# A change to a kernel

A Trainium2 kernel in raw Bass. Each change is traced through the code before it is run; then its result is given, and at the end why.

## The inputs

From the reference program:

~~~python
D_MODEL = 1024
BATCH = 1
SEQ = 1024
DEPTH = 2
DEC_BATCH = 1
DEC_SEQ = 32
PAST_LEN = 512
CHUNK = 64
ROPE_THETA = 10000.0
EPS = 1e-6
NEG_BIG = -1e30
LB_FLOOR = 1e-20
H_A = 6
DA = 32
DV_A = 64
H_B = 5
D_B = 64
H_I = 4
D_I = 64
TOPK_MAX = 256
H_C = 5
DK_C = 64
DV_C = 64
MIX = H_A * DV_A + H_B * D_B + H_C * DV_C
D_FF = 2816
CONV_W = 3
QB_A = 128
QB_B = CHUNK
IN_SIZES = (H_A * 2 * DA, H_A * 2 * DA, H_A * DV_A,
            H_B * D_B, H_B * D_B, H_B * D_B,
            H_I * D_I, D_I, H_I,
            H_C * DK_C, H_C * DK_C, H_C * DV_C, H_C * DV_C)
W_IN = int(sum(IN_SIZES))
IN_OFFSETS = tuple(int(o) for o in np.cumsum(IN_SIZES)[:-1])
kernel_name = "hymba_style_diff_dsa_hgrn2_streaming_step"
F32 = jnp.float32
_drawn_inputs = setup_inputs
def setup_inputs(seed: int = 0) -> dict:
    key = jax.random.key(seed)
    ks = jax.random.split(key, 25)
    def nrm(k, shape, scale):
        return scale * jax.random.normal(k, shape, F32)
    return {
        "x_prompt": nrm(ks[0], (BATCH, SEQ, D_MODEL), 1.0),
        "x_sample": nrm(ks[1], (DEC_BATCH, DEC_SEQ, D_MODEL), 1.0),
        "cache_a_k": nrm(ks[2], (DEPTH, DEC_BATCH, PAST_LEN, H_A, 2 * DA), 1.0),
        "cache_a_v": nrm(ks[3], (DEPTH, DEC_BATCH, PAST_LEN, H_A, DV_A), 1.0),
        "cache_b_k": nrm(ks[4], (DEPTH, DEC_BATCH, PAST_LEN, H_B, D_B), 1.0),
        "cache_b_v": nrm(ks[5], (DEPTH, DEC_BATCH, PAST_LEN, H_B, D_B), 1.0),
        "cache_b_kidx": nrm(ks[6], (DEPTH, DEC_BATCH, PAST_LEN, D_I), 1.0),
        "state_c": nrm(ks[7], (DEPTH, DEC_BATCH, H_C, DK_C, DV_C), 0.3),
        "state_ffn_conv": nrm(ks[8], (DEPTH, DEC_BATCH, CONV_W - 1, D_FF), 1.0),
        "norm1": 1.0 + nrm(ks[9], (DEPTH, D_MODEL), 0.02),
        "w_in": nrm(ks[10], (DEPTH, D_MODEL, W_IN), D_MODEL ** -0.5),
        "lam_q1": nrm(ks[11], (DEPTH, DA), 0.1),
        "lam_k1": nrm(ks[12], (DEPTH, DA), 0.1),
        "lam_q2": nrm(ks[13], (DEPTH, DA), 0.1),
        "lam_k2": nrm(ks[14], (DEPTH, DA), 0.1),
        "a_norm": 1.0 + nrm(ks[15], (DEPTH, DV_A), 0.02),
        "c_lower": nrm(ks[16], (DEPTH, H_C * DK_C), 0.1),
        "c_norm": 1.0 + nrm(ks[17], (DEPTH, DV_C), 0.02),
        "w_out": nrm(ks[18], (DEPTH, MIX, D_MODEL), 0.5 * MIX ** -0.5),
        "norm2": 1.0 + nrm(ks[19], (DEPTH, D_MODEL), 0.02),
        "ffn_up": nrm(ks[20], (DEPTH, D_MODEL, 2 * D_FF), D_MODEL ** -0.5),
        "ffn_conv_w": nrm(ks[21], (DEPTH, CONV_W, D_FF), CONV_W ** -0.5),
        "ffn_conv_b": nrm(ks[22], (DEPTH, D_FF), 0.01),
        "ffn_down": nrm(ks[23], (DEPTH, D_FF, D_MODEL), 0.5 * D_FF ** -0.5),
        "final_norm": 1.0 + nrm(ks[24], (D_MODEL,), 0.02),
    }
def setup_inputs(seed=0):
    import zlib
    import numpy as np
    out = dict(_drawn_inputs(seed))
    spreads = {}
    factors = {'state_c': 3.891,
     'lam_q2': 3.852,
     'lam_k2': 5.946,
     'a_norm': 7.896,
     'c_norm': 24.656,
     'norm2': 2.79,
     'ffn_conv_b': 8.0,
     'final_norm': 8.109,
     'cache_b_k': 2.905}
    for name, (base, spread) in spreads.items():
        noise = np.random.default_rng([zlib.crc32(name.encode()), seed]).standard_normal(out[name].shape)
        drawn = base * np.exp(spread * noise) if base else spread * noise
        out[name] = jnp.asarray(drawn.astype(out[name].dtype))
    for name, factor in factors.items():
        out[name] = (out[name] * factor).astype(out[name].dtype)
    return out
~~~

## The kernel

This version passes the check below. Parts that the changes do not touch are left out, as marked.

~~~python
import concourse.bass as bass
from concourse import mybir
from collections import namedtuple
from contextlib import ExitStack
F32 = mybir.dt.float32
ALU = mybir.AluOpType
ACT = mybir.ActivationFunctionType
AX = mybir.AxisListType.X
P = 128
L, DM, TP, TS, PAST = 2, 1024, 1024, 32, 512
T = TP + TS
KD = DM // P
HA, HB, HC, HI, D = 6, 5, 5, 4, 64
DFF = 2816
NF = DFF // P
EPS = 1e-6
NEG = -1e30
SENTINEL = -3e38
TOP_P, TOP_S = 256, (PAST + TS) // 4
HALF = TP // 2
C0 = (0, HALF + TS)
W = (HALF + TS, HALF)
GRP = (((0, 272), (272, 272)), ((0, 256), (256, 256)))
GMAX = 272
WMAX = 544
Unit = namedtuple("Unit", "slot col w nk key vt bias prompt")
UNITS = ([], [])
# ... lines 28 to 35 left out
NBIAS = 3328
R_IQ, R_IK, R_BQ, R_BK, R_CQ, R_CF, R_CG, R_IW, R_AQ, R_AK = 0, 256, 320, 640, 960, 1280, 1600, 1984, 2048, 2432
NPT = 22
FT = [(g, p, x) for g, ps in (("b", (0, 1, 3, 2)), ("a", (0, 1, 2))) for p in ps for x in range(2)]
FT += [("c", p, 0) for p in range(8)]
BUNDLES = []
# ... lines 42 to 44 left out
NB = len(BUNDLES)
BUNDLE_OF = [BUNDLES.index((g, p)) for g, p, x in FT]
ROPED = 7
C_AV, C_BV, C_CI, WN = 0, 384, 704, 1024
NCH, CW = 4, 256
SECTIONS = (("b", 8, (1, 2)), ("a", 14, (0,)), ("c", NPT, (3,)))
P_N1, P_N2, P_CONV, P_HIST, P_AG, P_CG, P_LI, PCOLS = 0, 8, 16, 104, 148, 149, 150, 152
LEVELS = (64, 32, 16, 8, 4, 2)
NL = 5
PARTS = ((0, 6), (6, 12), (12, 17), (17, 22))
HSLOTS = 8
NW, WSLOT, NRES, NTO = 3, 2048, 2, 2
SUM = KD - 2
QW, KW, VW = WMAX, 1056, 9 * P
Turn = namedtuple("Turn", "kind l h n p j g0 ng q")
TURNS, TILES, STAGE = [], [], {}
def _turn(kind, l, h, n=0, p=0, j=0, ng=1, load=None):
    g0 = TURNS[-1].g0 + TURNS[-1].ng if TURNS else 0
    if load is not None and load not in TILES[-NW:]:
        TILES.append(load)
    q = len(TILES) - 1 - TILES[::-1].index(load) if load is not None else -1
    TURNS.append(Turn(kind, l, h, n, p, j, g0, ng, q))
def _norm(l, h, which, j, direct=0):
    _turn("nsq", l, h, which, direct, j)
    _turn("nsc", l, h, which, direct, j, ng=0)
# ... lines 70 to 83 left out
def _added(kind, l, h, p, norm):
    for j in range(2):
        for n in range(KD):
            _turn(kind, l, h, n, p, j, load=(kind, l, h, n, p))
            if (n, j) == (2, 1):
                _norm(*norm, 0)
# ... lines 90 to 104 left out
def _finish(h):
    _norm(L, h, 2, 1)
    _turn("y", L, h, ng=0)
def _stage(name, make, *args):
    a = len(TURNS)
    make(*args)
    STAGE[name] = (a, len(TURNS))
# ... lines 112 to 115 left out
NG = TURNS[-1].g0 + TURNS[-1].ng
TILE_DONE = [max(t.g0 + t.ng for t in TURNS if t.q == q) for q in range(len(TILES))]
NORMS = [k for k, t in enumerate(TURNS) if t.kind == "nsq"]
PROJS = [(0, 0), (0, 1), (1, 0), (1, 1)]
LAST = {(t.kind, t.l, t.h, t.n, t.p): k for k, t in enumerate(TURNS)}
T_TURN = {(t.l, t.h, t.p, t.n): i for i, t in enumerate([t for t in TURNS if t.kind == "t"])}
ADDS = {k: i for i, k in enumerate([k for k, t in enumerate(TURNS) if t.kind in ("wo", "dn")])}
T_COUNT = {m: sum(1 for t in TURNS if t.kind == "t" and PROJS.index((t.l, t.h)) <= m) for m in range(4)}
def section_end(m, g):
    l, h = PROJS[m]
    return LAST["t", l, h, UNITS[h][-1].slot, [x for x in SECTIONS if x[0] == g][0][2][-1]] + 1
T_SECTION = {(m, g): sum(1 for t in TURNS[:section_end(m, g)] if t.kind == "t") for m in range(4) for g in "abc"}
B_SECTION = {g: max(r for r, x in enumerate(BUNDLES) if x[0] == g) for g in "abc"}
def groups_done(name):
    t = TURNS[STAGE[name][1] - 1]
    return t.g0 + t.ng
def stored(m, r):
    n = 0
    for i in range(m * NB + r + 1):
        if i % 2 == (m * NB + r) % 2:
            g, p = BUNDLES[i % NB]
            n += 1 if g == "c" else 3 if (g, p) == ("b", 3) else 2
    return 16 * n
Item = namedtuple("Item", "g pair hh unit first last")
HEADS = {"a": HA, "b": HB, "c": HC}
TILE_OF = {"a": (0, 1, 2), "c": (3, 4, 5), "b": (6, 7, 5)}
def _items(h):
    out = []
    for g in "ba":
        for pair in range(3):
            first, nh = len(out), min(2, HEADS[g] - 2 * pair)
            if g == "b":
                out += [Item(g, pair, hh, u, first, hh == nh - 1) for u in UNITS[h] for hh in range(nh)]
            else:
                out += [Item(g, pair, hh, u, first, True) for hh in range(nh) for u in UNITS[h]]
    return out
def half_of(it):
    return 1 if (it.g, it.pair) == ("b", 2) else it.hh
ITEMS = [_items(m % 2) for m in range(4)]
MAPS = {"a": 2, "b": 1}
I0, M0, G0, CB0, IV0 = [], [], [], [], []
# ... lines 157 to 169 left out
def kv_loads(m, j):
    if j >= 6:
        return 4 if m % 2 == 0 else 3
    return 7 if m % 2 == 0 else 5
def kv_loaded(m, j):
    jj = m * 9 + j
    return 16 * sum(kv_loads(i // 9, i % 9) for i in range(jj + 1) if i % 2 == jj % 2)
PICKS = [[u for u in UNITS[h] if u.nk > 2 * P] for h in range(2)]
ROUNDS = [[(TOP_P if u.prompt else TOP_S) // 8 for u in PICKS[h]] for h in range(2)]
BURST = 2
def _pick_steps(h):
    out = [("load", 0, 0), ("dots", 0, 0)]
    for y, r in enumerate(ROUNDS[h]):
        out += [("near", y, 0), ("far", y, 0)]
        n = -(-r // BURST)
        out += [("pick", y, z) for z in range(n)]
    return out
PICK_STEPS = [_pick_steps(h) for h in range(2)]
IX_LOADS = [7 + len(PICKS[0]), 5 + len(PICKS[1])]
CSTEPS = 10
MSTEPS = 4
HEAD_NORMS = ((("a", 0),), (("a", 1), ("c", 0)), (("a", 2), ("c", 1)), (("c", 2),))
NORM_PAIRS = [x for part in HEAD_NORMS for x in part]
NPAIR = len(NORM_PAIRS)
def pair_norm(m, g, pair):
    return NPAIR * m + NORM_PAIRS.index((g, pair))
def pair_norm_before(m, g, pair):
    if pair:
        return pair_norm(m, g, pair - 1) + 1
    return pair_norm(m - 1, g, 2) + 1 if m else 0
def turn_time(t):
    wide = GRP[t.h][t.j][1] / 1000
    if t.kind in ("y", "nsc"):
        return 0
    if t.kind == "nsq":
        return 4 if t.p else 2
    return 3 if t.kind == "t" else 13.3 * wide * (5.5 / 8 if t.kind == "dn" else 1)
# ... lines 207 to 234 left out
LAG = 6
def step_groups(m):
    items = ITEMS[m]
    firsts = sorted({it.first for it in items})
    out = ["b"]
    for s in range(len(items) + 3):
        g = items[min(s, len(items) - 1)].g
        if s - 3 in firsts and s > 3:
            g = max(g, "bac"[(firsts.index(s - 3) + 1) // 3], key="bac".index)
        out.append(g)
    return out
# ... lines 246 to 249 left out
        for i, (pe, act, dve, wait) in enumerate(step_times(kind, m)):
# ... lines 251 to 271 left out
def turns_of(*names):
    return [i for n in names for i in range(*STAGE[n])]
LEAD = 22
_first, _last = turns_of("P00", "P01"), turns_of("P11", "F10", "Y0")
STEPS = [(kind, m) for m in range(4) for kind in "XBCM"]
PLAN = "".join((
# ... lines 278 to 283 left out
class Lane:
    def __init__(self, eng):
        self.eng, self.passed = eng, {}
    def wait_ge(self, sem, n):
        if n > self.passed.get(id(sem), 0):
            self.passed[id(sem)] = n
            self.eng.wait_ge(sem, n)
class Chain:
    def __init__(self, lane, sem):
        self.lane, self.sem, self.n = lane, sem, 0
    def __call__(self, ins):
        self.n += 1
        ins.then_inc(self.sem, 1)
        self.lane.wait_ge(self.sem, self.n)
PROJ_BEFORE = (1, 2, 3, 3)
WO_DONE = [max(t.g0 + t.ng for t in TURNS if t.kind == "wo" and (t.l, t.h) == PROJS[m]) for m in range(4)]
DN_DONE = {(m, p): max(t.g0 + t.ng for t in TURNS if t.kind == "dn" and (t.l, t.h) == PROJS[m] and t.p == p)
           for m in range(4) for p in range(len(PARTS))}
def build(nc, io):
    ctx = ExitStack()
    with ctx:
        def sb(name, shape):
            return ctx.enter_context(nc.sbuf_tensor(name, shape, F32))
        def sem(name):
            return ctx.enter_context(nc.semaphore(name))
        ident, mean, hmean = sb("ident", [P, P]), sb("mean", [P, P]), sb("hmean", [P, P])
        lmask, bmask = sb("lmask", [P, NL, 32]), sb("bmask", [P, 4, 32])
# ... lines 311 to 324 left out
        stout, carry = sb("stout", [P, 2, 3, D]), sb("carry", [P, 3, D])
        bias = sb("bias", [P, NBIAS])
        heads = sb("heads", [P, 4, WMAX])
        kv = sb("kv", [P, 2, QW + KW + VW])
        scr = sb("scr", [P, 5120])
        PS = ctx.enter_context(nc.psum_tensor("PS", [P, 8, 512], F32))
        projT, projN = io["projT"], io["projN"]
# ... lines 332 to 338 left out
        zb = work_d[:, 6536:7082]
        s_const, s_mean = sem("s_const"), sem("s_mean")
        s_x = [[sem(f"s_x{h}{k}") for k in range(KD)] for h in range(2)]
        s_pre_exp, s_pre_sum, s_set = sem("s_pre_exp"), sem("s_pre_sum"), sem("s_set")
        s_w = [sem(f"s_w{i}") for i in range(NW)]
        s_mm, s_ea, s_res = sem("s_mm"), sem("s_ea"), sem("s_res")
        s_sq, s_acc, s_xn = sem("s_sq"), sem("s_acc"), sem("s_xn")
        s_tab, s_roped = sem("s_tab"), sem("s_roped")
        s_st = [sem("s_st0"), sem("s_st1")]
        s_to = [sem(f"s_to{i}") for i in range(NTO)]
        s_conv, s_th, s_h, s_tail, s_y = sem("s_conv"), sem("s_th"), sem("s_h"), sem("s_tail"), sem("s_y")
        d_self, d_own = sem("d_self"), sem("d_own")
        x_in, x_dots, x_relu, x_acc, x_bias = sem("x_in"), sem("x_dots"), sem("x_relu"), sem("x_acc"), sem("x_bias")
        s_kv = [sem("s_kv0"), sem("s_kv1")]
        s_sc, s_ng, s_ex, s_cb, s_iv = sem("s_sc"), sem("s_ng"), sem("s_ex"), sem("s_cb"), sem("s_iv")
        s_tr, s_pc, s_pv, s_o = sem("s_tr"), sem("s_pc"), sem("s_pv"), sem("s_o")
        c_s0, c_eg, c_x, c_ln, c_b = sem("c_s0"), sem("c_eg"), sem("c_x"), sem("c_ln"), sem("c_b")
        c_d, c_e, c_m, c_tk, c_kt = sem("c_d"), sem("c_e"), sem("c_m"), sem("c_tk"), sem("c_kt")
        c_su, c_st, c_pr, c_at, c_bk = sem("c_su"), sem("c_st"), sem("c_pr"), sem("c_at"), sem("c_bk")
        c_o, c_out, c_so = sem("c_o"), sem("c_out"), sem("c_so")
        m_in, m_sq, m_mn, m_ln = sem("m_in"), sem("m_sq"), sem("m_mn"), sem("m_ln")
        m_ri, m_th, s_ct = sem("m_ri"), sem("m_th"), sem("s_ct")
        def q_of(j):
            return kv[:, j % 2, 0:QW]
        def k_of(j):
            return kv[:, j % 2, QW:QW + KW]
        def v_of(j):
            return kv[:, j % 2, QW + KW:].rearrange("p (i c) -> p i c", c=P)
        def wtile(q, i, width=P):
            return wring[:, q % NW, i * width:(i + 1) * width]
        def weights_in(pe, q):
            pe.wait_ge(s_w[q % NW], 16 * (q // NW + 1))
        def dbank(g):
            return 6 + g % 2
        def bank_free(pe, g):
            pe.wait_ge(s_ea, max(0, g - 1))
        def xcols(h, c, cw):
            return slice(C0[h] + c, C0[h] + c + cw)
        def cols_of(t):
            if t.kind == "t":
                return UNITS[t.h][t.n].col, UNITS[t.h][t.n].col + UNITS[t.h][t.n].w
            return GRP[t.h][t.j][0], sum(GRP[t.h][t.j])
        def norms_before(k):
            return sum(1 for i in NORMS if i < k)
        def norm_of(k):
            t = TURNS[k]
            return max(i for i, z in enumerate(NORMS) if z < k and TURNS[z].h == t.h and (t.kind in ("t", "y") or TURNS[z].j == t.j))
        def last_user(k):
            a, b = cols_of(TURNS[k])
            return max([x.g0 + x.ng for x in TURNS[:k] if x.kind in ("f", "t", "a", "g") and cols_of(x)[0] < b and cols_of(x)[1] > a] + [0])
        def bbank(s, u):
            return 2 * (s % 2) if u.nk > 512 else s % 4
        def abank(s, u, x):
            return 2 * x if u.nk > 512 else 2 * (s % 2) + x
# ... lines 393 to 395 left out
        def pair_rows(g, pair):
            return D * min(2, HEADS[g] - 2 * pair)
        def square_of(kk, c, cw):
            return heads[:, kk // 2, GMAX * (kk % 2):GMAX * (kk % 2) + cw]
        def idx_views(h):
            nk = 544 if h == 0 else TP
            w, kw = W[h], KW if h == 0 else TP
            a = 2 * w
            b = a + kw
            c = b + 2 * nk
            return (scr[:, 0:a].rearrange("p (r t) -> p r t", r=2), scr[:, a:b],
                    scr[:, b:c].rearrange("p (r t) -> p r t", r=2), scr[:, c:c + nk])
        def soft(s, m):
            return scr[:, (2 * (s % 2) + m) * 1024:(2 * (s % 2) + m + 1) * 1024]
        pt = scr[:, 4096:5120].rearrange("p (i c) -> p i c", c=P)
        pt2 = scr[:, 3072:4096].rearrange("p (i c) -> p i c", c=P)
        def pt_of(it):
            return pt2 if it.g == "b" and it.hh else pt
        xl = scr[:, 0:3264].rearrange("p (i t) -> p i t", i=6)
        eb = scr[:, 3264:4352].rearrange("p (i t) -> p i t", i=2)
        bcum = scr[:, 4352:4896]
        md = scr[:, 3264:3904].rearrange("p (t c) -> p t c", t=4)
        ad = scr[:, 3904:4032].rearrange("p (t c) -> p t c", t=4)
        mds = scr[:, 4032:4192]
        qe, kd = bias[:, 0:544], bias[:, 544:1088]
        at_ = bias[:, 1088:2112].rearrange("p (h t c) -> p h t c", h=2, t=4)
        kdT = bias[:, 2112:2752].rearrange("p (t c) -> p t c", c=P)
        st = bias[:, 2752:3072].rearrange("p (t c) -> p t c", c=D)
        ats = bias[:, 3072:3136].rearrange("p (h c) -> p h c", h=2)
        cs0 = bias[:, 3136:3328].rearrange("p (g c) -> p g c", g=3)
        def sync_program(sp):
            sp.eng.dma_start(mean[:], io["mean"]).then_inc(s_mean, 16)
            for k in range(KD):
                sp.eng.dma_start(xT[:, k, 0:W[0]], io["xT"][k * P:(k + 1) * P, 0:W[0]]).then_inc(s_x[0][k], 16)
            def load_rest():
                for t, name in ((par, "params"), (fgain, "fgain"), (clow, "clow"), (ident, "ident"), (lmask, "lmask"), (bmask, "bmask"),
                                (hmean, "hmean")):
                    sp.eng.dma_start(t[:], io[name]).then_inc(s_const, 16)
                sp.eng.dma_start(scr[:, 0:256].rearrange("p (l c) -> p l c", l=L), io["lam"]).then_inc(s_const, 16)
                for k in range(KD):
                    sp.eng.dma_start(xT[:, k, C0[1]:T], io["xT"][k * P:(k + 1) * P, C0[1]:T]).then_inc(s_x[1][k], 16)
            def load_tile(q):
                kind, l, h, n, p = TILES[q]
                if q >= NW:
                    sp.wait_ge(s_mm, TILE_DONE[q - NW])
                if kind == "dn":
                    a, b = PARTS[p]
                    src = io["wd"][l, n, :, a * P:b * P]
                else:
                    src = {"f": lambda: io["wf"][l, n], "t": lambda: io["wn"][l, p], "wo": lambda: io["wo"][l, n],
                           "u": lambda: io["wu"][l, n]}[kind]()
                sp.eng.dma_start(wring[:, q % NW, 0:src.shape[1]], src).then_inc(s_w[q % NW], 16)
            def store_bundle(m, l, h, r):
                g, p = BUNDLES[r]
                s = (m * NB + r) % 2
                cols = slice(C0[h], C0[h] + W[h])
                if g == "c":
                    sp.wait_ge(s_ea, TURNS[LAST["f", l, h, 2 * ROPED + p, 0]].g0 + 1)
# ... lines 454 to 464 left out
            def store_rows(l, h, p, slot):
                i = T_TURN[l, h, p, slot]
                u = UNITS[h][slot]
                k = next(k for k, t in enumerate(TURNS) if (t.kind, t.l, t.h, t.p, t.n) == ("t", l, h, p, slot))
                sp.wait_ge(s_ea, TURNS[k].g0 + 1)
                r0 = C0[h] + u.col
                sp.eng.dma_start(projN[l, r0:r0 + u.w, p * CW:(p + 1) * CW], tout[:u.w, i % NTO, :]).then_inc(s_to[i % NTO], 16)
# ... lines 472 to 504 left out
            for i in range(NTO):
                sp.wait_ge(s_to[i], 16 * len([x for x in T_TURN.values() if x % NTO == i]))
            sp.wait_ge(c_so, 16 * HC * 4)
        def dense_tensor(pe):
            for k, t in enumerate(TURNS):
# ... lines 510 to 556 left out
            def dots(y, pr):
                u = PICKS[h][y]
                n = ndots + 4 * y + 2 * pr
                pe.wait_ge(x_relu, n)
                for a in range(0, u.nk, 512):
                    b = min(u.nk, a + 512)
                    for hh in range(2):
                        r = slice(D * hh, D * hh + D)
                        mm = nc.tensor.matmul(PS[:u.w, 2 * hh + a // 512, 0:b - a], iq[r, pr, u.col:u.col + u.w],
                                              ik[r, u.key + a:u.key + b], start=True, stop=True)
                        if b == u.nk:
                            mm.then_inc(x_dots, 1)
# ... lines 569 to 580 left out
        def att_tensor(pe, m):
# ... lines 582 to 615 left out
            def turned(s, z):
# ... lines 617 to 621 left out
                else:
                    pe.wait_ge(s_iv, IV0[m][s] + 1)
                pe.wait_ge(s_pc, G0[m][s] + z)
                for kt in range(4 * z, min(4 * z + 4, -(-u.nk // P))):
# ... lines 626 to 665 left out
        def head_means(pe, m, part):
            for g, p in HEAD_NORMS[part]:
                n = pair_norm(m, g, p)
                pw = pair_rows(g, p)
                pe.wait_ge(m_sq, n + 1)
                for z, (c, cw) in enumerate(GRP[m % 2]):
                    mm = nc.tensor.matmul(PS[:pw, mean_bank[g] + z, 0:cw], hmean[:pw, :pw], root_of[g][:pw, c:c + cw], start=True, stop=True)
                mm.then_inc(m_mn, 1)
        def hgrn_tensor(pe, m):
            h = m % 2
            for g in range(3):
                N, j, nh = 3 * m + g, 9 * m + 6 + g, 2 if g < 2 else 1
                zq, kk_, v = q_of(j), k_of(j), v_of(j)
                def pair(dst, lhs, rhs, sc, tc, w):
                    return nc.tensor.matmul(dst, lhs[:, sc:sc + w], rhs[:, tc:tc + w], start=True, stop=True)
# ... lines 681 to 695 left out
                for step in range(CSTEPS):
# ... lines 697 to 719 left out
                    elif step in (5, 6, 7):
# ... lines 721 to 725 left out
                        if step == 7:
                            if h == 0:
                                pe.wait_ge(c_st, N + 1)
                                for z in range(2, 7):
                                    for hh in range(nh):
                                        r = slice(D * hh, D * hh + D)
                                        lhs, rhs = (xl[r, z], xl[r, z]) if z < 6 else (kk_[r], zq[r])
                                        mm = pair(PS[0:32, 4 + hh, 32 * (z - 2):32 * (z - 1)], lhs, rhs, HALF, HALF, TS)
                            mm.then_inc(c_pr, 1)
                    elif step == 8:
                        pe.wait_ge(c_at, N + 1)
                        pe.wait_ge(c_bk, N + 1)
                        pe.wait_ge(c_st, N + 1)
# ... lines 739 to 753 left out
        def merge_tensor(pe, m):
            for step in range(MSTEPS):
                if step == 1:
                    head_means(pe, m, 3)
                yield
        def dense_scalar(act):
            pending = None
            for k, t in enumerate(TURNS):
# ... lines 762 to 772 left out
                elif t.kind == "nsc":
                    z = TURNS[k - 1]
                    act.wait_ge(s_xn, KD * (norms_before(k) - 1))
                    act.wait_ge(s_mm, z.g0 + 1)
                    nc.scalar.activation(inv[:, c:c + cw], PS[:, dbank(z.g0), 0:cw], ACT.Sqrt, bias=epst[:]).then_inc(s_ea, 1)
                elif t.kind in ("wo", "dn"):
                    i = ADDS[k]
# ... lines 780 to 782 left out
                elif t.kind == "f":
                    m = PROJS.index((t.l, t.h))
                    g, p, x = FT[t.n]
                    R = m * NB + BUNDLE_OF[t.n]
# ... lines 787 to 796 left out
                elif t.kind in ("a", "g"):
                    m = PROJS.index((t.l, t.h))
                    U = m * NF + t.n
# ... lines 800 to 851 left out
        def idx_scalar(act, m):
# ... lines 853 to 855 left out
            def relu(y, pr):
                u = PICKS[h][y]
                for hh in range(2):
                    n = ndots + 4 * y + 2 * pr + hh
                    act.wait_ge(x_dots, n + 1)
                    act.wait_ge(x_acc, max(0, n - 1))
                    src = PS[:u.w, 2 * hh:2 * hh + 2, :].rearrange("p b w -> p (b w)")[:, 0:u.nk]
                    nc.scalar.activation(rl[:u.w, hh, 0:u.nk], src, ACT.Relu, scale=D ** -0.5 * HI ** -0.5).then_inc(x_relu, 1)
            for what, y, z in PICK_STEPS[h]:
                if what == "load":
# ... lines 866 to 889 left out
        def att_scalar(act, m):
# ... lines 891 to 908 left out
            def copies(s, z):
                g, pair, hh, u, first, last = items[s]
                if 512 * z >= u.nk:
                    return
                act.wait_ge(s_pv, I0[m] + s - (hh if g == "b" else 0))
                act.wait_ge(s_tr, G0[m][s] + z + 1)
                n = min(4 * z + 4, -(-u.nk // P)) - 4 * z
                kw = min(P, u.nk - 512 * z)
                src = PS[:kw, 4, 0:n * P].rearrange("p (t w) -> p t w", w=P)
                nc.scalar.activation(pt_of(items[s])[:kw, 4 * z:4 * z + n, 0:u.w], src[:, :, 0:u.w], ACT.Copy).then_inc(s_pc, 1)
            def output(s):
                g, pair, hh, u, first, last = items[s]
                if not last:
                    return
                act.wait_ge(s_pv, I0[m] + s + 1)
                if m:
                    act.wait_ge(s_mm, WO_DONE[m - 1])
                both = s - hh if g == "b" else s
                r = slice(D * half_of(items[both]), D * half_of(items[s]) + D)
                nc.scalar.activation(catT[r, TILE_OF[g][pair], u.col:u.col + u.w], PS[r, 5, 0:u.w], ACT.Copy).then_inc(s_o, s + 1 - both)
# ... lines 929 to 944 left out
        def head_squares(act, m, part):
            for g, p in HEAD_NORMS[part]:
                pw, w = pair_rows(g, p), W[m % 2]
                act.wait_ge(s_ct, pair_norm_before(m, g, p))
                nc.scalar.activation(root_of[g][:pw, 0:w], catT[:pw, TILE_OF[g][p], 0:w], ACT.Square).then_inc(m_sq, 1)
                if g == "c":
                    act.wait_ge(m_in, 16 * (3 * m + p + 1))
                    nc.scalar.activation(gate_th[:pw, 0:w], gate[:pw, 0:w], ACT.Tanh, scale=0.5).then_inc(m_th, 1)
        def head_logs(act, m, part):
            for g, p in HEAD_NORMS[part]:
                pw, (c, cw) = pair_rows(g, p), GRP[m % 2][0]
                act.wait_ge(m_mn, pair_norm(m, g, p) + 1)
                dst = root_of[g][:pw, 0:2 * cw].rearrange("p (z w) -> p z w", z=2)
                nc.scalar.activation(dst, PS[:pw, mean_bank[g]:mean_bank[g] + 2, 0:cw], ACT.Ln, bias=epst[:pw]).then_inc(m_ln, 1)
        def head_roots(act, m, part):
            for g, p in HEAD_NORMS[part]:
                part_ = root_of[g][:pair_rows(g, p), 0:W[m % 2]]
                act.wait_ge(m_ln, pair_norm(m, g, p) + 1)
                nc.scalar.activation(part_, part_, ACT.Exp, scale=-0.5).then_inc(m_ri, 1)
        def load_gate(act, m, p):
            l, h = PROJS[m]
            pw, r0 = pair_rows("c", p), R_CG + P * p
            act.wait_ge(s_ct, pair_norm_before(m, "c", p))
            act.eng.dma_start(gate[:pw, 0:W[h]], projT[l, r0:r0 + pw, C0[h]:C0[h] + W[h]]).then_inc(m_in, 16)
        def hgrn_scalar(act, m):
# ... lines 970 to 975 left out
            for g in range(3):
# ... lines 977 to 979 left out
                for step in range(CSTEPS):
# ... lines 981 to 992 left out
                    elif step < 7:
                        if step == 3:
                            act.wait_ge(c_tk, N + 1)
                            src = PS[:, 4, :].rearrange("p (t c) -> p t c", c=P)[:, :, 0:pw]
                            ins = nc.scalar.activation(kdT[:, 0:4, 0:pw], src, ACT.Copy)
                            if h == 0:
                                ins = nc.scalar.activation(kdT[:TS, 4, 0:pw], PS[:TS, 5, 0:pw], ACT.Copy)
# ... lines 1000 to 1002 left out
                        if step == 2:
                            head_roots(act, m, g)
                            act.wait_ge(c_b, N + 1)
                            nc.scalar.activation(ebl[:pw, 0:4], bcum[:pw, 0:HALF].rearrange("p (i w) -> p i w", w=P)[:, :, P - 1], ACT.Exp)
                            if h == 0:
                                nc.scalar.activation(ebl[:pw, 4:5], bcum[:pw, WMAX - 1:WMAX], ACT.Exp)
                        for i in (2 * step - 4, 2 * step - 3):
                            ww = HALF if i in (2, 3) else w
                            buf = eb[:pw, i % 2, 0:ww]
                            if i == 1:
                                nc.scalar.activation(buf, bcum[:pw, 0:w], ACT.Exp).then_inc(c_e, 1)
                            else:
                                act.wait_ge(c_d, 9 * N + (1 if i == 0 else i))
                                nc.scalar.activation(buf, buf, ACT.Exp).then_inc(c_e, 1)
                    elif step == 8:
                        act.wait_ge(c_at, N + 1)
                        for hh in range(nh):
                            src = PS[:, 2 * hh:2 * hh + 2, :].rearrange("p b (t c) -> p (b t) c", c=256)
                            nc.scalar.activation(at_[0:64, hh, :, 64:128], src[0:64, :, 0:64], ACT.Copy)
                            nc.scalar.activation(at_[0:32, hh, :, 32:64], src[0:32, :, 64:96], ACT.Copy)
                            ins = nc.scalar.activation(at_[64:96, hh, :, 96:128], src[64:96, :, 64:96], ACT.Copy)
                        ins.then_inc(c_bk, 1)
                    elif step == 9:
                        act.wait_ge(c_o, N + 1)
                        tile = TILE_OF["c"][g]
                        ins = nc.scalar.activation(catT[:pw, tile, 0:HALF], PS[:pw, 5, 0:HALF], ACT.Copy, scale=0.5)
                        if h == 0:
                            ins = nc.scalar.activation(catT[:pw, tile, HALF:w], PS[:pw, 0, 0:TS], ACT.Copy, scale=0.5)
                        ins.then_inc(c_out, 1)
                        if g == 0:
                            load_pair(act, m, 8)
                        act.wait_ge(c_st, N + 1)
                        for hh in range(nh):
                            act.eng.dma_start(io["stateC"][l, 2 * g + hh, :, 1 - h, :], stout[D * hh:D * hh + D, h, g, :]).then_inc(c_so, 16)
                    yield
        def merge_scalar(act, m):
            for step in range(MSTEPS):
                if step == 0:
                    act.wait_ge(c_out, 3 * m + 3)
                    head_squares(act, m, 3)
                elif step == 2:
                    head_logs(act, m, 3)
                    head_roots(act, m, 3)
                yield
        def dense_vector(dve, step):
            pending = None
            def product():
                l, h, n, U = pending
                dve.wait_ge(s_th, U + 1)
                width = W[h] + (2 if h == 0 else 0)
                step(nc.vector.scalar_tensor_tensor(zb[:, 0:width], ab[:, n % 2, 2:2 + width], 1.0, zb[:, 0:width], ALU.add, ALU.mult))
                m = PROJS.index((l, h))
                gone = [p for p, (a, b) in enumerate(PARTS) if a <= n - HSLOTS < b]
# ... lines 1056 to 1062 left out
            for k, t in enumerate(TURNS):
# ... lines 1064 to 1076 left out
                elif t.kind == "g" and t.j == 1:
                    n, s = t.n, t.n % 2
                    U = PROJS.index((t.l, t.h)) * NF + n
# ... lines 1080 to 1091 left out
                    step(nc.vector.scalar_tensor_tensor(zb[:, 0:w], ab[:, s, 1:1 + w], cw[:, 1:2], zb[:, 0:w], ALU.mult, ALU.add))
                    nc.vector.scalar_tensor_tensor(zb[:, 0:w], ab[:, s, 0:w], cw[:, 0:1], zb[:, 0:w], ALU.mult, ALU.add).then_inc(s_conv, 1)
                    pending = (t.l, t.h, n, U)
                yield
        def idx_vector(dve, step, m):
# ... lines 1097 to 1105 left out
            for what, y, z in PICK_STEPS[h]:
                u = PICKS[h][y]
                wk = work[:u.w, 0:u.nk]
                if what in ("near", "far"):
                    for hh in range(2):
# ... lines 1111 to 1117 left out
                        else:
                            dve.wait_ge(x_acc, n)
                            nc.vector.scalar_tensor_tensor(wk, rl[:u.w, hh, 0:u.nk], iw[:u.w, u.slot, i:i + 1], wk, ALU.mult, ALU.add).then_inc(x_acc, 1)
                    if what == "far":
                        dve.wait_ge(x_acc, n + 1)
# ... lines 1123 to 1132 left out
        def att_vector(dve, step, m):
# ... lines 1134 to 1156 left out
            def combine(s):
                g, pair, hh, u, first, last = items[s]
                i = s % 4
                if g == "b":
                    dve.wait_ge(s_ex, M0[m][s] + 1)
                    step(nc.vector.reciprocal(rs[:u.w, i, 0:1], sums[:u.w, i, 0:1]))
                    p0 = soft(s, 0)[:u.w, 0:u.nk]
                    nc.vector.tensor_scalar(p0, p0, rs[:u.w, i, 0:1], None, ALU.mult).then_inc(s_iv, 1)
                    return
                dve.wait_ge(s_ex, M0[m][s] + 2)
# ... lines 1167 to 1169 left out
                step(nc.vector.tensor_scalar(p1, p1, rs[:u.w, i, 1:2], None, ALU.mult))
                nc.vector.scalar_tensor_tensor(p0, p0, rs[:u.w, i, 0:1], p1, ALU.mult, ALU.add).then_inc(s_cb, 1)
            yield
            for s in range(len(items) + 3):
# ... lines 1174 to 1178 left out
        def head_apply(dve, step, m, g, p):
            l, h = PROJS[m]
            pw, w = pair_rows(g, p), W[h]
            x, n = catT[:pw, TILE_OF[g][p], 0:w], pair_norm(m, g, p)
            gain = hgain[:pw, l, "ac".index(g):"ac".index(g) + 1]
            if g == "c":
                dve.wait_ge(m_th, 3 * m + p + 1)
                y = gate[:pw, 0:w]
                step(nc.vector.scalar_tensor_tensor(y, gate_th[:pw, 0:w], 1.0, y, ALU.add, ALU.mult))
            dve.wait_ge(m_ri, n + 1)
            ins = nc.vector.scalar_tensor_tensor(x, x, gain, root_of[g][:pw, 0:w], ALU.mult, ALU.mult)
            if g == "c":
                step(ins)
                ins = nc.vector.tensor_tensor(x, x, y, ALU.mult)
            ins.then_inc(s_ct, 1)
        def hgrn_vector(dve, step, m):
            l, h = PROJS[m]
            for g in range(3):
                N, j, nh = 3 * m + g, 9 * m + 6 + g, 2 if g < 2 else 1
                pw, w = D * nh, W[h]
                zq, zf = q_of(j)[:pw, 0:w], k_of(j)[:pw, 0:w]
                b = bcum[:pw]
                sg, x2 = xl[:pw, 1, 0:w], xl[:pw, 2, 0:w]
                def halves(a, hw, ww):
                    z = a[:, 0:ww].rearrange("p (i x w) -> p i x w", x=2, w=hw)
                    return z[:, :, 0, :], z[:, :, 1, :]
                def diff(i):
                    e = eb[:pw, i % 2]
                    if i >= 2:
                        dve.wait_ge(c_m, 10 * N + i - 1)
                    if i == 0:
                        bt = b[:, 0:HALF].rearrange("p (i w) -> p i w", w=P)
                        ins = nc.vector.tensor_tensor(e[:, 0:HALF].rearrange("p (i w) -> p i w", w=P),
                                                      bt[:, :, P - 1:P].to_broadcast([pw, 4, P]), bt, ALU.subtract)
                        if h == 0:
                            ins = nc.vector.tensor_tensor(e[:, HALF:w], b[:, w - 1:w].to_broadcast([pw, TS]), b[:, HALF:w], ALU.subtract)
                    elif i < 8:
                        hw, ww = LEVELS[i - 2], HALF if i < 4 else w
                        b0, b1 = halves(b, hw, ww)
                        e0, e1 = halves(e, hw, ww)
                        ref = b0[:, :, hw - 1:hw].to_broadcast([pw, ww // (2 * hw), hw])
                        nc.vector.tensor_tensor(e0, ref, b0, ALU.subtract)
                        ins = nc.vector.tensor_tensor(e1, b1, ref, ALU.subtract)
                    else:
                        bt = b[:, 0:w].rearrange("p (i w) -> p i w", w=2)
                        ref = bt[:, :, 0:1].to_broadcast([pw, w // 2, 2])
                        et = e[:, 0:w].rearrange("p (i w) -> p i w", w=2)
                        ins = nc.vector.tensor_tensor(et, *((bt, ref) if i == 8 else (ref, bt)), ALU.subtract)
# ... lines 1227 to 1243 left out
                for s in range(CSTEPS):
# ... lines 1245 to 1272 left out
                    if s == 5:
                        dve.wait_ge(c_su, N + 1)
                        dve.wait_ge(c_so, 16 * HC * max(0, m - 1))
                        if h == 0:
                            dve.wait_ge(c_o, max(0, N - 3))
                        for t in range(4):
                            src = carry[:pw, g, :] if t == 0 else st[:pw, t, :]
                            dst = st[:pw, t + 1, :] if t < 3 else (carry if h == 0 else stout[:, 1])[:pw, g, :]
                            su = PS[:pw, 4, D * t:D * t + D]
                            if h == 0 and t == 0:
                                ins = nc.vector.tensor_copy(dst, su)
                            else:
                                ins = nc.vector.scalar_tensor_tensor(dst, src, ebl[:pw, t:t + 1], su, ALU.mult, ALU.add)
                            if t < 3:
                                step(ins)
                        if h == 0:
                            step(ins)
                            dve.wait_ge(c_s0, 32 * (l + 1))
                            ins = nc.vector.scalar_tensor_tensor(stout[:pw, 0, g, :], cs0[:pw, g, :], ebl[:pw, 4:5], PS[:pw, 4, 4 * D:5 * D],
                                                                 ALU.mult, ALU.add)
                        ins.then_inc(c_st, 1)
                    elif s in (2, 3) and s - 2 < len(HEAD_NORMS[g]):
                        head_apply(dve, step, m, *HEAD_NORMS[g][s - 2])
                    elif s == 7:
                        dve.wait_ge(c_pr, N + 1)
                        for hh in range(nh):
                            src = PS[:, 2 * hh:2 * hh + 2, :].rearrange("p b (t c) -> p (b t) c", c=256)[:, :, 96:256]
                            lm = lmask[:].rearrange("p l w -> p (l w)").unsqueeze(1).to_broadcast([P, 4, NL * 32])
                            step(nc.vector.tensor_tensor(md, src, lm, ALU.mult))
                            step(nc.vector.tensor_reduce(ad, md.rearrange("p t (l w) -> p t w l", w=32), AX, ALU.add))
                            ins = nc.vector.tensor_tensor(at_[:, hh].rearrange("p t (j w) -> p t j w", w=32),
                                                          ad.unsqueeze(2).to_broadcast([P, 4, 4, 32]),
                                                          bmask[:].unsqueeze(1).to_broadcast([P, 4, 4, 32]), ALU.mult)
                            if hh < nh - 1 or h == 0:
                                step(ins)
                            if h == 0:
                                step(nc.vector.tensor_tensor(mds[:TS], PS[:TS, 4 + hh, 0:NL * 32], lmask[:TS].rearrange("p l w -> p (l w)"), ALU.mult))
                                ins = nc.vector.tensor_reduce(ats[:TS, hh, :], mds[:TS].rearrange("p (l w) -> p w l", w=32), AX, ALU.add)
                                if hh < nh - 1:
                                    step(ins)
                        ins.then_inc(c_at, 1)
                    yield
        def merge_vector(dve, step, m):
            for s in range(MSTEPS):
                if s == 3:
                    head_apply(dve, step, m, *HEAD_NORMS[3][0])
                yield
        def pool_program(pool):
            own = Chain(pool, d_own)
            for k, t in enumerate(TURNS):
                if t.kind in ("wo", "dn"):
# ... lines 1324 to 1326 left out
                    pool.wait_ge(s_xn, KD * norms_before(k))
                    nc.gpsimd.tensor_tensor(x, x, res[:, i % NRES, 0:cw], ALU.add).then_inc(s_res, 1)
                    if t.kind == "wo" or t.p == 3:
                        total, here = xn[:, SUM, c:c + cw], xn[:, SUM + 1, c:c + cw]
# ... lines 1331 to 1334 left out
                        else:
                            own(nc.gpsimd.tensor_tensor(here, x, x, ALU.mult))
                            ins = nc.gpsimd.tensor_tensor(total, total, here, ALU.add)
                            if t.n == KD - 1:
                                ins.then_inc(s_acc, 1)
# ... lines 1340 to 1359 left out
                own(nc.gpsimd.tensor_tensor(x1, x1, sin, ALU.mult))
                nc.gpsimd.tensor_tensor(y2, y2, x1, ALU.add).then_inc(s_roped, 1)
        def both(turns, steps):
            for x in PLAN:
                next(turns if x == "d" else steps)
        with nc.Block() as block:
            @block.sync
            def _(sp):
                sync_program(Lane(sp))
            @block.gpsimd
            def _(eng):
                pool_program(Lane(eng))
            @block.tensor
            def _(eng):
                pe = Lane(eng)
                make = {"X": idx_tensor, "B": att_tensor, "C": hgrn_tensor, "M": merge_tensor}
                pe.wait_ge(s_mean, 16)
                both(dense_tensor(pe), (None for kind, m in STEPS for _ in make[kind](pe, m)))
            @block.scalar
            def _(eng):
                act = Lane(eng)
                make = {"X": idx_scalar, "B": att_scalar, "C": hgrn_scalar, "M": merge_scalar}
                act.wait_ge(s_pre_sum, 1)
                lam2 = scr[:, 256:260].rearrange("p (l m) -> p l m", l=L)
                nc.scalar.activation(lower[:], lower[:], ACT.Exp)
                nc.scalar.activation(lam2, lam2, ACT.Exp).then_inc(s_pre_exp, 1)
                both(dense_scalar(act), (None for kind, m in STEPS for _ in make[kind](act, m)))
            @block.vector
            def _(eng):
# ... lines 1389 to 1399 left out
                step(nc.vector.tensor_tensor(prod, lam[:, :, :, 0, :], lam[:, :, :, 1, :], ALU.mult))
                nc.vector.tensor_reduce(lam2, prod, AX, ALU.add).then_inc(s_pre_sum, 1)
                step(nc.vector.tensor_tensor(hgain[:, :, 0], par[:, :, P_AG], par[:, :, P_LI + 1], ALU.mult))
                step(nc.vector.tensor_scalar(hgain[:, :, 1], par[:, :, P_CG], 0.5, None, ALU.mult))
# ... lines 1404 to 1416 left out
def kernel(**inputs):
# ... lines 1418 to 1452 left out
    def tiles(w, width):
        l_, k_, n_ = w.shape
        return w.reshape(l_, k_ // P, P, n_ // width, width).transpose(0, 3, 2, 1, 4).reshape(l_, n_ // width, P, -1)
# ... lines 1456 to 1458 left out
    def table(width):
        inv = (10000.0 ** (-np.arange(0, width, 2, dtype=np.float32).astype(np.float64) / width)).astype(np.float32)
        ang = (pos[None, :] * inv[:, None]).astype(np.float32).astype(np.float64)
        return [np.tile(x, (2 * P // width, 1)).astype(np.float32) for x in (np.cos(ang), np.sin(ang))]
    s_, t_ = np.arange(32)[:, None], np.arange(32)[None, :]
    lm = [((s_ // (2 * h) == t_ // (2 * h)) & (s_ % (2 * h) < h) & (t_ % (2 * h) >= h)) for h in (16, 8, 4, 2)]
    lm.append((s_ // 2 == t_ // 2) & (s_ <= t_))
    lmask = np.tile(np.stack(lm, axis=1), (4, 1, 1)).astype(np.float32)
    bmask = np.repeat((np.arange(P)[:, None] // 32 == np.arange(4)[None, :])[:, :, None], 32, axis=2).astype(np.float32)
    def per_feature(x, k):
        return x.reshape(L, k, P).transpose(0, 2, 1)
# ... lines 1470 to 1480 left out
    def cached(k, heads):
        return a[k][:, 0].reshape(L, PAST, heads * D).transpose(0, 2, 1)
    def cached_v(k, heads):
        return a[k][:, 0].reshape(L, PAST // P, P, heads * D).transpose(0, 2, 1, 3)
# ... lines 1485 to 1495 left out
    io = {k[3:]: nc.dram_tensor(k, v.shape, F32, kind="ExternalInput").ap() for k, v in arrays.items()}
    io.update({k: nc.dram_tensor("out_" + k, v, F32, kind="ExternalOutput").ap() for k, v in outs.items()})
# ... lines 1498 to 1501 left out
    def group(m):
        n = len(cols[m])
        rows = lambda r0, h: pT[:, r0:r0 + h * D][:, :, cols[m]].reshape(L, h, D, n).transpose(0, 3, 1, 2)[:, None]
        vals = lambda c0, h: pN[:, cols[m], c0:c0 + h * D].reshape(L, 1, n, h, D)
        tail = tl[:, :, :, 2 * m:2 * m + 2].transpose(0, 3, 2, 1).reshape(L, 1, 2, DFF)
        return (rows(R_AK, HA), vals(C_AV, HA), rows(R_BK, HB), vals(C_BV, HB), rows(R_IK, 1)[:, :, :, 0],
                sC[:, None, :, :, m], tail)
    return (y[:, cols[0]].T[None], y[:, cols[1]].T[None]) + group(0) + group(1)
~~~

## The check

Each version is built for the chip and then run in the instruction-level simulator with its race detector on. The run must end, and the outputs must be finite and agree with the reference within bounds. A version can fail by a data race, a semaphore race, a deadlock, NaN or inf, wrong values, a read of memory that it has not written, or a refusal by the build. The simulator fills memory that was never written with NaN and refuses most reads of bytes that still belong to an earlier tile.

## Change 1, to the kernel above

~~~diff
--- before.py
+++ after.py
@@ -355,6 +355,7 @@
         c_s0, c_eg, c_x, c_ln, c_b = sem("c_s0"), sem("c_eg"), sem("c_x"), sem("c_ln"), sem("c_b")
         c_d, c_e, c_m, c_tk, c_kt = sem("c_d"), sem("c_e"), sem("c_m"), sem("c_tk"), sem("c_kt")
         c_su, c_st, c_pr, c_at, c_bk = sem("c_su"), sem("c_st"), sem("c_pr"), sem("c_at"), sem("c_bk")
+        c_zero, c_md = sem("c_zero"), sem("c_md")
         c_o, c_out, c_so = sem("c_o"), sem("c_out"), sem("c_so")
         m_in, m_sq, m_mn, m_ln = sem("m_in"), sem("m_sq"), sem("m_mn"), sem("m_ln")
         m_ri, m_th, s_ct = sem("m_ri"), sem("m_th"), sem("s_ct")
@@ -414,7 +415,7 @@
         xl = scr[:, 0:3264].rearrange("p (i t) -> p i t", i=6)
         eb = scr[:, 3264:4352].rearrange("p (i t) -> p i t", i=2)
         bcum = scr[:, 4352:4896]
-        md = scr[:, 3264:3904].rearrange("p (t c) -> p t c", t=4)
+        md = [scr[:, a:a + 640].rearrange("p (t c) -> p t c", t=4) for a in (3264, 4192)]
         ad = scr[:, 3904:4032].rearrange("p (t c) -> p t c", t=4)
         mds = scr[:, 4032:4192]
         qe, kd = bias[:, 0:544], bias[:, 544:1088]
@@ -1015,8 +1016,9 @@
                                 act.wait_ge(c_d, 9 * N + (1 if i == 0 else i))
                                 nc.scalar.activation(buf, buf, ACT.Exp).then_inc(c_e, 1)
                     elif step == 8:
-                        act.wait_ge(c_at, N + 1)
+                        act.wait_ge(c_zero, m + 1)
                         for hh in range(nh):
+                            act.wait_ge(c_md, HC * m + 2 * g + hh + 1)
                             src = PS[:, 2 * hh:2 * hh + 2, :].rearrange("p b (t c) -> p (b t) c", c=256)
                             nc.scalar.activation(at_[0:64, hh, :, 64:128], src[0:64, :, 0:64], ACT.Copy)
                             nc.scalar.activation(at_[0:32, hh, :, 32:64], src[0:32, :, 64:96], ACT.Copy)
@@ -1193,6 +1195,7 @@
             ins.then_inc(s_ct, 1)
         def hgrn_vector(dve, step, m):
             l, h = PROJS[m]
+            nc.vector.memset(bias[:, 1088:2112], 0.0).then_inc(c_zero, 1)
             for g in range(3):
                 N, j, nh = 3 * m + g, 9 * m + 6 + g, 2 if g < 2 else 1
                 pw, w = D * nh, W[h]
@@ -1295,14 +1298,17 @@
                         head_apply(dve, step, m, *HEAD_NORMS[g][s - 2])
                     elif s == 7:
                         dve.wait_ge(c_pr, N + 1)
+                        heads_before = HC * m + 2 * g
+                        lm = lmask[:].rearrange("p l w -> p (l w)").unsqueeze(1).to_broadcast([P, 4, NL * 32])
                         for hh in range(nh):
                             src = PS[:, 2 * hh:2 * hh + 2, :].rearrange("p b (t c) -> p (b t) c", c=256)[:, :, 96:256]
-                            lm = lmask[:].rearrange("p l w -> p (l w)").unsqueeze(1).to_broadcast([P, 4, NL * 32])
-                            step(nc.vector.tensor_tensor(md, src, lm, ALU.mult))
-                            step(nc.vector.tensor_reduce(ad, md.rearrange("p t (l w) -> p t w l", w=32), AX, ALU.add))
-                            ins = nc.vector.tensor_tensor(at_[:, hh].rearrange("p t (j w) -> p t j w", w=32),
-                                                          ad.unsqueeze(2).to_broadcast([P, 4, 4, 32]),
-                                                          bmask[:].unsqueeze(1).to_broadcast([P, 4, 4, 32]), ALU.mult)
+                            nc.vector.tensor_tensor(md[hh], src, lm, ALU.mult).then_inc(c_md, 1)
+                        for hh in range(nh):
+                            dve.wait_ge(c_md, heads_before + hh + 1)
+                            step(nc.vector.tensor_reduce(ad, md[hh].rearrange("p t (l w) -> p t w l", w=32), AX, ALU.add))
+                            for i in range(4):
+                                r = slice(32 * i, 32 * i + 32)
+                                ins = nc.vector.tensor_copy(at_[r, hh, :, r], ad[r])
                             if hh < nh - 1 or h == 0:
                                 step(ins)
                             if h == 0:
~~~

### Trace

1. The hunks in order.
- Semaphores `c_zero` and `c_md` are added.
- `md` becomes two buffers, `scr[:, 3264:3904]` and `scr[:, 4192:4832]`.
- `hgrn_scalar` step 8 waits on `c_zero >= m + 1` and, per head, on `c_md >= HC * m + 2 * g + hh + 1`, in place of `c_at >= N + 1`.
- `hgrn_vector` opens with a memset of `bias[:, 1088:2112]`, the bytes of `at_`, that increments `c_zero`.
- In step 7, all PSUM reads go first, one per head. Then, per head, come a reduce into `ad` and four diagonal copies into `at_`, replacing the `bmask` product.

2. Counts of `c_md`. With HC = 5, each m gives nh = 2, 2, 1. For m = 0 the thresholds are g=0: 1, 2; g=1: 3, 4; g=2: 5. For m = 1, g = 0 they start at 5 + 0 + 0 + 1 = 6. For m = 3, g = 2 the threshold is 15 + 4 + 1 = 20, and the increments total 4 * 5 = 20. Only the Vector queue increments it, in the same order as the waits number it. `c_zero` reaches m + 1 once per pass, and the Lane drops repeated waits for g = 1 and 2. Both counts agree, and no other engine increments either semaphore.

3. Can the new waits deadlock? ACT step 8 waits for the PSUM products. Those wait for `c_pr >= N + 1`, which PE raises in its step 7, before its own step 8 waits for `c_at`, `c_bk`, `c_st`. The Vector reduce waits on `c_md`, which its preceding products raise. None of them waits for `c_bk`. No cycle is formed by the printed lines.

4. Are the contents of `at_` equal to the old ones? The old product wrote `ad * bmask` on every 32-column block: `ad` where partition // 32 == j, and 0 elsewhere. ACT then overwrote rows 0:64, columns 64:128; rows 0:32, columns 32:64; and rows 64:96, columns 96:128. The new copies take `at_[r, hh, :, r]`, shape [32, 4, 32], from `ad[r]`, also [32, 4, 32], with r = 0:32, 32:64, 64:96, 96:128. What neither writer touches is rows 32:64 columns 0:32, rows 64:128 columns 0:64, and rows 96:128 columns 64:96. The memset supplies zero there. For g = 1 and 2 the same blocks are rewritten and the zero blocks are not touched. For g = 2 only hh = 0 is used.

5. Does anything overwrite the zeros between the memset and g = 2? The other views of `bias` are `qe` 0:544, `kd` 544:1088, `kdT` 2112:2752, `st` 2752:3072, `ats` 3072:3136 and `cs0` 3136:3328. None intersects 1088:2112. The memset covers 1024 columns = 2 * 4 * 128 exactly. Index selection for the next pass rewrites `bias`, but the memset runs again for each m.

6. Can ACT and Vector write the same bytes of `at_` now that they run together? Diagonal blocks have row block = column block; ACT's three regions have row block < column block. They are interleaved within a partition yet share no byte. ACT against the memset is ordered by `act.wait_ge(c_zero, m + 1)`. Vector copies against the memset are on the same queue, and completed `step` waits in `head_apply` stand between: each waits for a later instruction of a strict FIFO engine. PE reads `at_` only after `c_at` and `c_bk`, and the `c_at` instruction follows the memset on Vector.

7. Write after read on `at_`: PE step 8 of pair N-1 reads it. PE issues step 7 of pair N afterwards, and the Trainium skill's TensorE page says matmuls start and complete in program order. `c_pr >= N + 1` therefore covers those reads. Vector waits for it directly. ACT no longer waits for `c_at`, but `c_md` is raised by a product issued after the `c_pr` wait, so it is covered as well.

8. PSUM banks. The product for hh reads banks 2hh and 2hh+1, and ACT reads the same banks only after `c_md` for that hh. For hh = 0, ACT on banks 0 and 1 may coincide with Vector's product on banks 2 and 3. With h = 0, Vector's `mds` product reads bank 4 + hh, while ACT is on banks 0 to 3. PE step 8 writes output read back from banks 5 and 0; it waits for both `c_at` and `c_bk`, which follow every read. No two engines meet in a bank here.

9. The second product buffer, 4192:4832, overlaps `eb` half 1 (3808:4352) and `bcum` (4352:4896). Is either still live? ACT reads `bcum` at step 2 for `ebl` and for the i = 1 exponential. ACT writes `eb` through i = 9 in step 6. The level products consume those under `c_e` and feed PE, whose `c_pr` increment closes the pair matrices. Vector's reads of `bcum` in `diff` go up to i = 9, before step 7 on its own queue. The level code is partly left out, but the unchanged first buffer and `ad` / `mds` already overwrite both `eb` halves at this point. The `bcum` readers printed are all earlier than that. `ad` 3904:4032 and `mds` 4032:4192 touch neither product buffer.

10. Next pair: could ACT write scratch while the reduce still reads `md[1]`, since the `c_at` wait has gone from step 8? ACT step 9 waits for `c_o >= N + 1`; PE raises that after step 8, which waited for `c_at >= N + 1`. ACT's step 0 of the next pair and `load_pair(act, m, 8)` come after this. Between steps 8 and 9 only dense turns run on ACT, with their own semaphores. The removed order is restored there.

11. Vector's own hazards in step 7. Each product is waited for by `c_md` before its reduce. `ad` is waited for by `step` before the four copies. Is `ad` of head 0 read fully before head 1 rewrites it? For nh = 2, `step(ins)` follows the fourth copy, and the three earlier ones finish first on a FIFO engine. For h = 1 with the last head, `ins` is the fourth copy and carries `c_at`. For h = 0 the last `ins` is the `ats` reduce. Each final instruction gets a single increment. Partition starts 0, 32, 64, 96 are the same for source and destination.

12. Is the attention bias still being read when the memset starts? The memset is issued on the first advance of the C generator, after `att_vector` has ended. Its last `combine` waits for `s_ex >= M0[m][s] + 2`, hence for the final ACT exponentials, after the "b" items that come first. The lines that read `bias` in attention are left out, so a reader on another engine cannot be excluded by text. But a score read must precede its exponential, and the final exponential is waited for. The previous pass's PE reads of `at_` preceded `c_o`, ACT's step 9 and the whole X and B phases. The cross-engine order holds on the printed lines.

13. Weighing. No printed line gives a certain fault. The riskiest accesses are the early memset, closed by the last `combine` wait on `s_ex`, and `md[1]` over `bcum`, closed by `dve.wait_ge(c_pr, N + 1)`. The remaining doubt lies in omitted bias readers and level code. The forecast is that the version passes.

Verdict before the run: it passes the check (chance of passing: 83 in 100).

### Result

The version passed the check. It also gave the right result on a Trainium2 chip.

## Why change 1 passed

A near version failed with a data race:

~~~text
PsumBankConflict: PSUM bank conflict (core 0): Activation READ(PS) and the earlier DVE READ(PS) both use PSUM bank 0, partitions 0-31, and nothing orders them: the earlier instruction is DVE instruction #702 and engine Activation is only synchronized with DVE instructions through #701.
Prior Instruction I-23623 : DVE TensorTensor wait:S[c_pr]>=1 out=[dt.float32@scr_set+3264:[[5120, 128], [1, 640]]] in=[dt.float32@PS_set+96:[[4096, 128], [256, 4], [1, 160]], dt.float32@lmask_set:[[160, 128], [0, 4], [1, 160]]] op=AluOpType.mult  update:S[d_self]++1
[cut]
~~~

From that version to this one (the hunks that bear on the fault; one other is left out):

~~~diff
--- before.py
+++ after.py
@@ -356,5 +356,5 @@
         c_d, c_e, c_m, c_tk, c_kt = sem("c_d"), sem("c_e"), sem("c_m"), sem("c_tk"), sem("c_kt")
         c_su, c_st, c_pr, c_at, c_bk = sem("c_su"), sem("c_st"), sem("c_pr"), sem("c_at"), sem("c_bk")
-        c_zero = sem("c_zero")
+        c_zero, c_md = sem("c_zero"), sem("c_md")
         c_o, c_out, c_so = sem("c_o"), sem("c_out"), sem("c_so")
         m_in, m_sq, m_mn, m_ln = sem("m_in"), sem("m_sq"), sem("m_mn"), sem("m_ln")
@@ -416,5 +416,5 @@
         eb = scr[:, 3264:4352].rearrange("p (i t) -> p i t", i=2)
         bcum = scr[:, 4352:4896]
-        md = scr[:, 3264:3904].rearrange("p (t c) -> p t c", t=4)
+        md = [scr[:, a:a + 640].rearrange("p (t c) -> p t c", t=4) for a in (3264, 4192)]
         ad = scr[:, 3904:4032].rearrange("p (t c) -> p t c", t=4)
         mds = scr[:, 4032:4192]
@@ -1017,7 +1017,7 @@
                                 nc.scalar.activation(buf, buf, ACT.Exp).then_inc(c_e, 1)
                     elif step == 8:
-                        act.wait_ge(c_pr, N + 1)
                         act.wait_ge(c_zero, m + 1)
                         for hh in range(nh):
+                            act.wait_ge(c_md, HC * m + 2 * g + hh + 1)
                             src = PS[:, 2 * hh:2 * hh + 2, :].rearrange("p b (t c) -> p (b t) c", c=256)
                             nc.scalar.activation(at_[0:64, hh, :, 64:128], src[0:64, :, 0:64], ACT.Copy)
@@ -1300,9 +1299,12 @@
                     elif s == 7:
                         dve.wait_ge(c_pr, N + 1)
+                        heads_before = HC * m + 2 * g
+                        lm = lmask[:].rearrange("p l w -> p (l w)").unsqueeze(1).to_broadcast([P, 4, NL * 32])
                         for hh in range(nh):
                             src = PS[:, 2 * hh:2 * hh + 2, :].rearrange("p b (t c) -> p (b t) c", c=256)[:, :, 96:256]
-                            lm = lmask[:].rearrange("p l w -> p (l w)").unsqueeze(1).to_broadcast([P, 4, NL * 32])
-                            step(nc.vector.tensor_tensor(md, src, lm, ALU.mult))
-                            step(nc.vector.tensor_reduce(ad, md.rearrange("p t (l w) -> p t w l", w=32), AX, ALU.add))
+                            nc.vector.tensor_tensor(md[hh], src, lm, ALU.mult).then_inc(c_md, 1)
+                        for hh in range(nh):
+                            dve.wait_ge(c_md, heads_before + hh + 1)
+                            step(nc.vector.tensor_reduce(ad, md[hh].rearrange("p t (l w) -> p t w l", w=32), AX, ALU.add))
                             for i in range(4):
                                 r = slice(32 * i, 32 * i + 32)
~~~

The easiest place to break is PSUM. Once ACT no longer waits for `c_at`, its off-diagonal copies and Vector's masked products read the same banks, `2 * hh` and `2 * hh + 1`.

The near version let ACT start after `act.wait_ge(c_pr, N + 1)`, which only says PE has finished. The message names the pair: an Activation read of bank 0, and DVE instruction #702, the TensorTensor reading `PS_set+96` into `scr_set+3264`. ACT was synchronized only through #701. Two reads suffice: the Trainium skill's PSUM page says two engines in one bank and quadrant collide, reads against reads included.

Here each product carries `.then_inc(c_md, 1)`, and ACT waits for `HC * m + 2 * g + hh + 1` before it touches that head's banks. Only Vector increments `c_md`, 5 times per m and 20 in all, so every threshold names one product. For hh = 0, ACT may be in banks 0 and 1 while Vector is in 2 and 3. The original kernel was protected by `act.wait_ge(c_at, N + 1)`.

Two `md` buffers let both products run before the reduces. The second, at 4192:4832, covers part of `bcum`, whose printed readers finish before `dve.wait_ge(c_pr, N + 1)` lets the products start.

The trace in hindsight. The forecast was right. Step 8, with the counts of step 2, decided it: `c_md` separates ACT from the product head by head.

Step 6 is false in "completed `step` waits in `head_apply` stand between" for g = 0. There `HEAD_NORMS[0]` holds only `("a", 0)`, and the `step` calls in `head_apply` stand under `if g == "c"`. Printed waits that do stand between are the `step(ins)` calls at `s == 5` and, in step 7, the `c_md` wait and the `step` on the reduce.

Step 1 is too wide in "all PSUM reads go first, one per head". Only the `md` products moved to the front; with h = 0 the `mds` product still reads bank 4 + hh inside the second loop, as step 8 says.

Step 9 rested partly on left-out level code, and step 12 on left-out readers of `bias`. The clean run with the race detector settles both for the simulator. The chip gave the right result too.

To carry over. When a wait on a later result is loosened so that two engines share a phase, check every PSUM bank and quadrant both touch, reads against reads included, and require an order that follows from the other engine's own access (for example a wait on its increment, or on that of a later compute instruction on that engine), not just from the producer.
